# A change to a kernel

A Trainium2 kernel in raw Bass. Each change is traced through the code before it is run; then its result is given, and at the end why.

## The inputs

From the reference program:

~~~python
D_MODEL = 1024
BATCH = 1
SEQ = 512
DEPTH = 2
CTX_LEN = 256
GRID_W = 64
N_MIXERS = 2
N_CONV_LAYERS = (DEPTH + 1) // 2
N_RET_LAYERS = DEPTH // 2
CONV_WIDTH = 31
RET_HEADS = 4
RET_DK = D_MODEL // RET_HEADS
RET_DV = D_MODEL // RET_HEADS
RET_QK = RET_HEADS * RET_DK
RET_V = RET_HEADS * RET_DV
RET_IN = 2 * RET_QK + 3 * RET_V
RET_CHUNK = 128
FFN_DIM = ((8 * D_MODEL // 3 + 127) // 128) * 128
FFN_CONV_WIDTH = 3
ROPE_BASE = 10000.0
NORM_EPS = 1e-6
GN_EPS = 1e-5
kernel_name = "hybrid_conformer_retention_dit"
_drawn_inputs = setup_inputs
def setup_inputs(seed: int = 0) -> dict:
    key = jax.random.key(seed)
    ks = jax.random.split(key, 32)
    f32 = jnp.float32
    d, f = D_MODEL, FFN_DIM
    na, nb = N_CONV_LAYERS, N_RET_LAYERS
    def nrm(k, shape, scale):
        return jax.random.normal(k, shape, f32) * scale
    base_decay = jnp.asarray(np.log(-np.log(1.0 - 2.0 ** (-5.0 - np.arange(RET_HEADS)))), dtype=f32)
    return {
        "x": nrm(ks[0], (BATCH, SEQ, d), 1.0),
        "c": nrm(ks[1], (BATCH, d), 1.0),
        "ctx": nrm(ks[2], (BATCH, CTX_LEN, d), 1.0),
        "c_ctx": nrm(ks[3], (d,), 1.0),
        "ada_w": nrm(ks[4], (DEPTH, d, 6 * d), 0.5 * d ** -0.5),
        "ada_b": nrm(ks[5], (DEPTH, 6 * d), 0.01),
        "norm1_g": 1.0 + nrm(ks[6], (DEPTH, d), 0.02),
        "norm2_g": 1.0 + nrm(ks[7], (DEPTH, d), 0.02),
        "conv_pw1_w": nrm(ks[8], (na, d, 2 * d), d ** -0.5),
        "conv_pw1_b": nrm(ks[9], (na, 2 * d), 0.01),
        "conv_dw_w": nrm(ks[10], (na, CONV_WIDTH, d), CONV_WIDTH ** -0.5),
        "conv_dw_b": nrm(ks[11], (na, d), 0.01),
        "conv_ln_g": 1.0 + nrm(ks[12], (na, d), 0.02),
        "conv_ln_b": nrm(ks[13], (na, d), 0.01),
        "conv_pw2_w": nrm(ks[14], (na, d, d), d ** -0.5),
        "conv_pw2_b": nrm(ks[15], (na, d), 0.01),
        "ret_w_in": nrm(ks[16], (nb, d, RET_IN), d ** -0.5),
        "ret_w_out": nrm(ks[17], (nb, RET_V, d), RET_V ** -0.5),
        "ret_decay_f": base_decay[None, :] + nrm(ks[18], (nb, RET_HEADS), 0.01),
        "ret_decay_b": base_decay[None, :] + nrm(ks[19], (nb, RET_HEADS), 0.01),
        "ret_gn_f": 1.0 + nrm(ks[20], (nb, RET_V), 0.02),
        "ret_gn_b": 1.0 + nrm(ks[21], (nb, RET_V), 0.02),
        "ffn_w_in": nrm(ks[22], (DEPTH, d, 2 * f), d ** -0.5),
        "ffn_dw_w": nrm(ks[23], (DEPTH, FFN_CONV_WIDTH, f), FFN_CONV_WIDTH ** -0.5),
        "ffn_dw_b": nrm(ks[24], (DEPTH, f), 0.01),
        "ffn_w_out": nrm(ks[25], (DEPTH, f, d), f ** -0.5),
        "final_g": 1.0 + nrm(ks[26], (d,), 0.02),
    }
def setup_inputs(seed=0):
    import zlib
    import numpy as np
    out = dict(_drawn_inputs(seed))
    spreads = {}
    factors = {'ada_b': 2.978,
     'norm1_g': 5.068,
     'norm2_g': 6.264,
     'conv_pw1_b': 8.0,
     'conv_dw_b': 8.0,
     'conv_ln_g': 8.0,
     'conv_ln_b': 8.0,
     'conv_pw2_b': 8.0,
     'ret_gn_f': 8.0,
     'ret_gn_b': 8.0,
     'ffn_dw_b': 8.0,
     'final_g': 2.792}
    for name, (base, spread) in spreads.items():
        noise = np.random.default_rng([zlib.crc32(name.encode()), seed]).standard_normal(out[name].shape)
        drawn = base * np.exp(spread * noise) if base else spread * noise
        out[name] = __import__('jax').numpy.asarray(drawn.astype(out[name].dtype))
    for name, factor in factors.items():
        out[name] = (out[name] * factor).astype(out[name].dtype)
    return out
~~~

## The kernel

This version passes the check below. Parts that the changes do not touch are left out, as marked.

~~~python
from contextlib import ExitStack
import concourse.bass as bass
from concourse import mybir
F32 = mybir.dt.float32
F32R = mybir.dt.float32r
ALU = mybir.AluOpType
ACT = mybir.ActivationFunctionType
ds = bass.ds
P = 128
D = 1024
KT = D // P
LAT, CTX = 512, 256
TOK = LAT + CTX
LT, CT = LAT // P, CTX // P
# ... lines 15 to 18 left out
TAPS = 31
PAD = TAPS // 2
CTX_PAD = PAD + LAT + PAD + 1
CTX_OUT = CTX_PAD - PAD
OUTW = CTX_OUT + CTX
HALF = OUTW // 2
# ... lines 25 to 32 left out
RING = 4
# ... lines 34 to 36 left out
RET = FFN0 + FFN_BLOCKS
# ... lines 38 to 42 left out
PARTS_BEFORE = [sum(NORM_PARTS[:n]) for n in range(7)]
FULL = KT // 2
OUT_BANK = [0, 1, 2, 3]
def tail_uses(parts):
    return FULL + (KT - FULL) * parts
S_XT = 0
S_PW1 = S_XT + 12
S_LN = S_PW1 + 2 * KT
# ... lines 51 to 66 left out
def sq_count(norm, u, t=None):
    if u < FULL and t is None:
        return SQ_BEFORE[norm] + u + 1
    at = 0 if norm == 2 and u < FULL else (3 * FULL if norm == 2 else FULL)
    return SQ_BEFORE[norm] + at + FULL * t + u % FULL + 1
def add_count(norm, u, t=None):
    if u < FULL and t is None:
# ... lines 74 to 81 left out
FFN_DW_W = 512
GROUP = 4
FIRST_GROUPS = [0, 2, 1, 3]
EVEN_TAPS, ODD_TAPS = (TAPS + 1) // 2, TAPS // 2
DVE_EVEN = 12
# ... lines 87 to 92 stand in the diff
             ffn_w_out, final_g, eye, ages, tri_low, tri_up, rope_row, rope_col, token_cols, out):
    with ExitStack() as stack:
        def sb(name, shape, dt=F32, where=stack):
            return where.enter_context(nc.sbuf_tensor(name, shape, dt))
        def sem(name):
            return stack.enter_context(nc.semaphore(name))
        X = sb("X", [P, KT, TOK])
        H_hi = sb("H_hi", [P, KT, TOK], F32R)
        H_lo = sb("H_lo", [P, KT, TOK], F32R)
# ... lines 102 to 104 left out
        rstd = sb("rstd", [P, TOK])
# ... lines 106 to 126 left out
        with ExitStack() as ph:
# ... lines 128 to 133 left out
            odd_row = sb("odd_row", [P, 2, HALF + 1], F32, ph)
            even_row = sb("even_row", [P, 2, HALF + 1], F32, ph)
            tap_even = sb("tap_even", [P, 2, HALF + 1], F32, ph)
# ... lines 137 to 167 left out
        def conv_rows(b):
            return conv[:, b, :].rearrange("p (m f) -> p f m", f=2)
# ... lines 170 to 189 left out
        ps = stack.enter_context(nc.psum_tensor("ps", [P, 8, 512], F32))
        rstd_rows = ps[:, 4:6, :].rearrange("p a b -> p (a b)")[:, 0:TOK]
        sum_acc, even_acc = ps[:, 3, 0:HALF], ps[:, 4, 0:HALF + 1]
# ... lines 193 to 195 left out
        unit_done = sem("unit_done")
        slot_read = [sem("slot_read0"), sem("slot_read1")]
# ... lines 198 to 227 left out
        h0_lo_ready = sem("h0_lo_ready")
        sq_ready = sem("sq_ready")
        ssq_ready = sem("ssq_ready")
        sq_summed = sem("sq_summed")
        modulated = sem("modulated")
# ... lines 233 to 239 stand in the diff
        prod_added = sem("prod_added")
        conv_ready = sem("conv_ready")
        std_ready = sem("std_ready")
        rstd_ready = sem("rstd_ready")
        scaled = sem("scaled")
# ... lines 245 to 250 stand in the diff
        ln_scaled = sem("ln_scaled")
        ln_silu = sem("ln_silu")
        x_updated = sem("x_updated")
        g_first = sem("g_first")
# ... lines 255 to 279 left out
        LATS, CTXS = slice(0, LAT), slice(LAT, TOK)
        FIRST_CTX = [ps[:, 2, 0:CTX], ps[:, 6, 0:CTX]]
        def part(t):
            return slice(t * PART, (t + 1) * PART)
        def groups(both):
            return [(0, LATS), (1, CTXS)] if both else [(0, LATS)]
        def stat_bank(norm, t):
            bank = (1, 4, 5)[t] if norm < 2 else 6 + (PARTS_BEFORE[norm] + t) % 2
            return ps[:, bank, 0:PART]
# ... lines 289 to 292 left out
            return mod[:, layer, 24 * half + j, m:m + 1]
        def conv_part(j, t):
            return conv[:, j, t * PART:(t + 1) * PART] if t < 2 else conv[:, j, CTX_OUT:OUTW]
        def taps_at(layer):
# ... lines 297 to 302 stand in the diff
        def load_first(eng, m, half):
            rows = slice(half * D // 2, (half + 1) * D // 2)
            g = FIRST_GROUPS[m]
            eng.dma_start(ada_first[m][half], ada_w[0][rows, g * GROUP * P:(g + 1) * GROUP * P]
                          .rearrange("(k p) n -> p k n", p=P)).then_inc(ada_first_in[m], 16)
        @block.sync
        def _(sp):
# ... lines 310 to 334 left out
            def load(unit, r, src):
                if not (isinstance(unit, int) and unit < RING):
                    sp.wait_ge(lo_ready, unit - (RING - 1))
# ... lines 338 to 352 left out
            def load_ffn(first, layer):
                w_in, w_out = ffn_w_in[layer], ffn_w_out[layer]
                f = 0
                for n in CHUNKS:
                    load_pairs(first, w_in[:, f * P:], F, n)
                    load_cols(first + n, w_out[f * P:(f + n) * P, :], 4)
                    first += n + 4
# ... lines 360 to 366 stand in the diff
                    load(unit, unit % RING, pw2_w[0][:, col:col + P])
            def load_group(m):
                layer, g = (m % 2, m // 2 - 2 + (4 if m % 2 == 0 else 0)) if m < 20 else (1, m - 12)
                for half in range(2):
                    sp.wait_ge(ada_done, 2 * m - 1 + half)
                    rows = slice(half * D // 2, (half + 1) * D // 2)
# ... lines 373 to 388 left out
            for h in range(HEADS):
                for part in range(5):
                    for u in range(2):
                        unit = 2 * (RET + 5 * h + part) + u
                        load(unit, unit % RING, ret_w_in[0][:, part * D + h * DH + u * P:part * D + h * DH + (u + 1) * P])
            load_cols(RET_OUT, ret_w_out[0], KT // 2)
            load_ffn(FFN1, 1)
            for t in range(2):
                for jj in range(KT // 2):
                    n = 4 * t + jj
                    sp.wait_ge(slot_read[n % 2], (S_OUT + n) // 2 + 1)
# ... lines 400 to 404 left out
        def _(pool):
            nc.gpsimd.memset(mean_of[:], 1.0 / D).then_inc(filled, 1)
# ... lines 407 to 413 left out
            for half in range(2):
                load_first(pool, 2, half)
            for half in range(2):
                pool.wait_ge(ada_done, 1 + half)
# ... lines 418 to 443 stand in the diff
            for h in range(HEADS):
                if h == 0:
                    pool.wait_ge(h_lo_ready, KT * PARTS_BEFORE[4])
                    for dst, src in ((iota, ages), (tlow, tri_low), (tup, tri_up)):
# ... lines 448 to 454 left out
        def _(pe):
            def mm(o, a, b, first, last):
                return nc.tensor.matmul(o, a, b, start=first, stop=last, skip_group_check=True)
            def slot_free(s, half):
                p = s % 2
                if half is None:
# ... lines 461 to 467 stand in the diff
                    for k in range(k0, kt if k1 is None else k1):
                        if ready is not None and n == 0:
                            pe.wait_ge(ready[0], ready[1] + (k + 1))
# ... lines 471 to 476 stand in the diff
            def slot(p, bank):
                return ps[:, 3 * p + bank, :]
            def pair_block(blk, q, s, half, src, both, ready):
                slot_free(s, half)
                for h in range(2):
                    streams = [(slot(s % 2, h), LATS)]
                    if both:
                        streams.append((slot(s % 2, 2)[:, h * CTX:(h + 1) * CTX], CTXS))
                    unit_product(2 * blk + h, 2 * q + h, KT, src, streams, ready)
            def sum_squares(norm, t):
# ... lines 487 to 489 left out
                mm(stat_bank(norm, t), mean_of[:], rstd[:, part(t)], True, True).then_inc(sq_summed, 1)
# ... lines 491 to 498 left out
            def first_two(blk, s, kt, src, both, ready):
                streams = [[(ps[:, u, :], LATS)] + ([(FIRST_CTX[u], CTXS)] if both else []) for u in range(2)]
                slot_free(s, None)
                for u in range(2):
                    unit_product(2 * blk + u, u, kt, src, streams[u], ready, None, 0, kt - 1)
                for u in range(2):
                    unit_product(2 * blk + u, u, kt, src, streams[u], ready, unit_done, kt - 1)
            def out_phase(blk, s, kt, src, both, ready):
                first_two(blk, s, kt, src, both, ready)
                for i in range(2):
                    for u in range(4):
                        if i == 0 and u < 2:
                            continue
                        slot_free(s + u, s // 2 + 2 * i + u // 2)
                        streams = [(slot((s + u) % 2, 0), LATS)] + \
                            ([(slot((s + u) % 2, 2)[:, 0:CTX], CTXS)] if both else [])
                        unit_product(2 * blk + 4 * i + u, u, kt, src, streams, ready)
            def part_slot_free(s, n):
                if n < 2:
                    slot_free(s + n, None)
                elif n >= 6:
                    pe.wait_ge(slot_read[(s + n) % 2], (s + n) // 2 - 2)
# ... lines 521 to 529 left out
            def retention_out(blk, s, norm):
                src, early = (y_hi, y_lo), KT - 2
                streams = [[(ps[:, OUT_BANK[u], :], LATS)] for u in range(FULL)]
# ... lines 533 to 544 left out
            def out_phase_norm(blk, s, kt, src, both, ready, norm):
                first_two(blk, s, kt, src, both, ready)
                for u in range(2, FULL):
                    slot_free(s + u, None)
                    streams = [(slot((s + u) % 2, 0), LATS)] + \
# ... lines 550 to 566 left out
            def ada_transposes(m):
# ... lines 568 to 570 left out
                for t in range(GROUP):
                    o = nc.tensor.transpose(ps[:, 7, t * P:(t + 1) * P], ada_row(m)[:, t * P:(t + 1) * P], ident[:])
                o.then_inc(ada_T, 1)
            def token_transposes(t):
                pe.wait_ge(tokens_in[t], 32)
                for jj in range(KT // 2):
                    s = S_XT + 4 * t + jj
                    slot_free(s, None)
                    for a in range(2):
                        for tt in range(2):
                            m = nc.tensor.transpose(slot(s % 2, 0)[:, a * PART + tt * P:a * PART + (tt + 1) * P],
# ... lines 582 to 586 left out
            def par_transposes(blocks, bank):
                for n, (j, rows) in enumerate(blocks):
                    m = nc.tensor.transpose(ps[:, bank, n * P:n * P + rows], prow[0:rows, j, :], ident[0:rows, 0:rows])
# ... lines 590 to 595 left out
            mm(ps[:, 4, :], mean_of[:], flat_sq[:, LATS], True, True)
            mm(ps[:, 5, 0:CTX], mean_of[:], flat_sq[:, CTXS], True, True).then_inc(rows_ready, 1)
            pe.wait_ge(silu_c_ready, 2)
            pe.wait_ge(par_ready, 1)
            ada_products(0)
            pe.wait_ge(tap_rows, 16 * 4)
            par_transposes([(2, 128), (3, 120), (4, 66), (5, 66)], 1)
            ada_transposes(0)
# ... lines 604 to 611 stand in the diff
            ada_products(2)
            first_block(0, 2, 4)
            ada_transposes(2)
            pe.wait_ge(par_ready, 2)
            first_block(1, 0, 1)
# ... lines 617 to 621 left out
            ada_products(4)
            first_block(1, KT // 2, KT)
            ada_transposes(4)
            ada_products(5)
# ... lines 626 to 637 stand in the diff
                    ada_transposes(4 * i + (2 * q + 4))
                    ada_products(4 * i + (2 * q + 5))
            pw1_body(0)
            with pe.Fori(1, KT // 2) as i:
# ... lines 642 to 644 left out
            for j in range(KT):
# ... lines 646 to 650 left out
                pe.wait_ge(conv_ready, j + 1)
                mm(slot(0, 0), mean_of[:], conv[:, j, 0:LAT], j == 0, j == KT - 1)
                m = mm(slot(0, 2)[:, 0:CTX], mean_of[:], conv[:, j, CTX_OUT:OUTW], j == 0, j == KT - 1)
# ... lines 654 to 659 left out
            src = (H_hi, H_lo)
            for t in range(3):
                for i in range(4):
                    n = 4 * t + i
                    part_slot_free(S_PW2, n)
                    unit_product(2 * PW2 + i, i, KT, src, [(slot(n % 2, n // 2 % 3)[:, 0:PART], part(t))],
                                 (h_lo_ready, KT * (PARTS_BEFORE[1] + t)), unit_done if t == 2 else part_done)
# ... lines 667 to 671 left out
            def ffn(blk, s, layer, both):
                norm = 2 + 2 * layer
                last = 2 if both else 1
                H = (H_hi, H_lo)
# ... lines 676 to 721 left out
            def context_state(h, s):
                slot_free(s + 3, None)
                pe.wait_ge(slot_read[0], (s + 2) // 2 + 1)
# ... lines 725 to 731 left out
            for h in range(HEADS):
# ... lines 733 to 751 left out
                if h == 0:
                    pe.wait_ge(h_lo_ready, h_at + 3 * KT)
                    token_major(blk, toks2(1)).then_inc(unit_done, 2)
                blk += 1
                slot_free(s + 2, None)
                token_major(blk, toks4(0) + toks2(0)).then_inc(unit_done, 2)
# ... lines 758 to 769 left out
                for d in range(2):
                    blk += 1
                    slot_free(s + 4 + 2 * d, None)
                    token_major(blk, toks4(0)).then_inc(unit_done, 2)
# ... lines 774 to 776 left out
                    for i in range(LT):
                        o = ps[:, 3 + i // 2, (i % 2) * DH:(i % 2 + 1) * DH]
                        js = range(0, i + 1) if d == 0 else range(i, LT)
                        for n, j in enumerate(js):
                            at = sum((LT - a) if d == 0 else (a + 1) for a in range(j)) + (i - j if d == 0 else i)
# ... lines 782 to 800 left out
        def _(act):
            A = nc.scalar.activation
            def split_hi(unit, r):
                if isinstance(unit, int):
                    if unit >= UNITS:
                        return
                    act.wait_ge(raw_ready[r], 16 * (unit // RING + 1))
                    if unit >= RING:
                        act.wait_ge(unit_done, unit - (RING - 1))
                A(w_hi[:, r, :], w_raw[:, r, :], ACT.Copy).then_inc(hi_ready, 1)
            def split_hi_at(base, i, off):
                unit = base + off
                if isinstance(i, int):
                    return split_hi(unit + 4 * i, unit % RING)
                act.wait_ge(raw_ready[unit % RING], 16 * i + 16 * (unit // RING + 1))
                act.wait_ge(unit_done, 4 * i + (unit - (RING - 1)))
                A(w_hi[:, unit % RING, :], w_raw[:, unit % RING, :], ACT.Copy).then_inc(hi_ready, 1)
            def bank(p, b):
                return ps[:, 3 * p + b, :]
            def square(norm, u, w, t=None):
# ... lines 821 to 826 left out
                A((rstd if u == 0 else sq[:, u % 2])[:, cols], X[:, u, cols], ACT.Square).then_inc(sq_ready, 1)
            def root(norm, t):
                act.wait_ge(sq_summed, PARTS_BEFORE[norm] + t + 1)
                A(rstd[:, part(t)], stat_bank(norm, t), ACT.Sqrt, bias=eps[:, 0:1]).then_inc(std_ready, 1)
            def norm_hi(norm, t, tiles):
                n_at = KT * (PARTS_BEFORE[norm] + t)
                def hi(j):
                    b = norm_buf[j % 4][:, part(t)]
                    if norm == 1:
                        act.wait_ge(modulated, KT * t + j + 1)
                        A(H_hi[:, j, part(t)], b, ACT.Copy).then_inc(h_hi_ready, 1)
                    else:
                        A(H_hi[:, j, part(t)], b, ACT.Identity, bias=shift(norm, t, j)).then_inc(h_hi_ready, 1)
# ... lines 840 to 851 left out
            def ada_copy(m):
                act.wait_ge(ada_done, 2 * m + 2)
                if not isinstance(m, int) or m:
                    act.wait_ge(ada_T, m)
                A(ada_row(m), ps[:, 6, :], ACT.Copy).then_inc(ada_row_ready, 1)
# ... lines 857 to 861 left out
            for s in range(S_PW1):
                t, jj = s // 4, s % 4
                if s == 8:
                    act.wait_ge(par_ready, 1)
                    for v in range(2):
                        A(silu_c[:, :, v], par[:, C_COL + 8 * v:C_COL + 8 * v + 8], ACT.Silu).then_inc(silu_c_ready, 1)
                act.wait_ge(xT_done, s + 1)
                A(X[:, 2 * jj:2 * jj + 2, part(t)], bank(s % 2, 0).rearrange("p (a n) -> p a n", a=2), ACT.Copy) \
                    .then_inc(slot_read[s % 2], 1)
            act.wait_ge(tok_var, 2)
            A(tok_rstd[:], tok_mv[:, :, 1], ACT.Sqrt, bias=eps[:, 0:1]).then_inc(tok_std, 1)
            ada_copy(0)
            ada_copy(1)
            split_hi(0, 0)
            def first_hi(j):
                act.wait_ge(mod_ready, 2 if j < KT // 2 else 4)
                act.wait_ge(xn_ready, j + 1)
                for m, toks in groups(True):
                    a = A(H_hi[:, j, toks], xn(j, toks), ACT.Identity, scale=gain[:, 0, 0, j, m:m + 1],
                          bias=mod[:, 0, j, m:m + 1])
# ... lines 882 to 884 left out
            split_hi(1, 1)
            ada_copy(2)
            ada_copy(3)
            split_hi(2, 2)
# ... lines 889 to 926 stand in the diff
            def center_squares(t):
                for j in range(KT):
                    if t == 0 or j < KT - 1:
                        act.wait_ge(centered, (0, 8, 15)[t] + j + 1)
                    else:
                        act.wait_ge(slot_read[t - 1], S_LN // 2 + 1)
                    if j >= 4:
                        act.wait_ge(stat_used, 7 * t + j - 3)
                    A(norm_buf[j % 4][:, part(t)], conv_part(j, t), ACT.Square).then_inc(stat_sq, 1)
# ... lines 936 to 942 left out
            def gated(p, both, gates, bias=None, lat=None, ctx=None):
                for m, toks in groups(both):
                    if m == 0:
                        src = bank(p, 0) if lat is None else ps[:, lat, :]
                    else:
                        src = bank(p, 2)[:, 0:CTX] if ctx is None else ctx
                    a = A(tmp[:, p, toks], src, ACT.Identity,
                          scale=gates[m], bias=0.0 if bias is None else bias[m])
                a.then_inc(slot_read[p], 1)
            def gated_part(p, b, t, gates, bias=None):
                A(tmp[:, p, part(t)], bank(p, b)[:, 0:PART], ACT.Identity, scale=gates[t // 2],
                  bias=0.0 if bias is None else bias[t // 2]).then_inc(slot_read[p], 1)
            def out_phase(blk, s, x_at, both, layer, gate_at):
                for i in range(2):
                    for u in range(4):
                        p = u % 2
                        split_hi_at(2 * blk, i, u + 3)
                        act.wait_ge(unit_done, 4 * i + (2 * blk + u + 1))
# ... lines 961 to 964 left out
            def by_parts(unit, first, s, x_at, e0, parts, layer, gate_at, norm, done_at, beside, bias=False):
                for t in range(parts):
                    for i in range(4):
# ... lines 968 to 970 left out
                        if t == parts - 1:
                            act.wait_ge(unit_done, unit + i + 1)
# ... lines 973 to 999 left out
            def out_phase_norm(blk, s, x_at, both, layer, gate_at, norm):
                for u in range(FULL):
                    p = u % 2
                    split_hi(2 * blk + u + 3, (u + 3) % RING)
                    act.wait_ge(unit_done, 2 * blk + u + 1)
# ... lines 1005 to 1022 left out
            def ffn(blk, s, layer, both, x_at):
                f = 0
                for c_no, n in enumerate(CHUNKS):
                    act.wait_ge(x_updated, x_at)
                    def pairs(i):
                        for q in range(2):
# ... lines 1029 to 1032 left out
                            act.wait_ge(unit_done, 4 * i + (2 * blk + 2 * q + 2))
# ... lines 1034 to 1041 left out
                            A(tmp[:, q, 0:w], tmp[:, q, 0:w], ACT.Silu).then_inc(g_silu, 1)
                            act.wait_ge(slot_read[q], i + (s // 2 + 1))
                            A(mid_hi[:, ds(2 * i + q, 1), 0:w], m32[:, q:q + 1, 0:w], ACT.Copy).then_inc(mid_hi_ready, 1)
# ... lines 1045 to 1057 left out
            A(ngam[:], decay_log[:], ACT.Exp).then_inc(lg_step, 1)
# ... lines 1059 to 1063 left out
            def y_parts(h):
                act.wait_ge(yT_done, h + 1)
                for f in range(2):
                    A(y_hi[:, 2 * h + f, :], ps[:, 6 + f, :], ACT.Copy).then_inc(y_hi_ready, 1)
            for h in range(HEADS):
# ... lines 1069 to 1075 left out
                A(decay[:, 1, :], decay[:, 1, :], ACT.Exp, scale=ngam[:, ab[1]]).then_inc(decay_exp, 1)
# ... lines 1077 to 1081 left out
                act.wait_ge(unit_done, 2 * (blk + 2) + 2)
                A(V[:].rearrange("p a b -> p (a b)"), ps[:, 0:2, :].rearrange("p a b -> p (a b)"), ACT.Copy)
                act.wait_ge(rot_step, 15 * h + 15)
                A(vctx.rearrange("p a b -> p (a b)"), ps[:, 2, :], ACT.Copy).then_inc(slot_read[0], 1)
# ... lines 1086 to 1088 left out
                A(state[:].rearrange("p d f v -> p (d f v)"), ps[:, 3:5, :].rearrange("p a b -> p (a b)"),
                  ACT.Copy).then_inc(slot_read[1], 1)
                act.wait_ge(score_read, LT * (h + 1))
                A(decay[:, 0, :], iota[:], ACT.Exp, scale=lgam[:, ab[0]], bias=lgam[:, ab[0]])
                A(decay[:, 1, :], iota[:], ACT.Exp, scale=ngam[:, ab[1]], bias=lgam512[:, ab[1]]).then_inc(decay_exp, 1)
                for d in range(2):
                    act.wait_ge(unit_done, 2 * (blk + 3 + d) + 2)
                    if 2 * h + d >= 1:
                        act.wait_ge(y_step, 3 * h + d)
                    A(gate.rearrange("p a b -> p (a b)"), ps[:, 0:2, :].rearrange("p a b -> p (a b)"), ACT.Silu) \
                        .then_inc(slot_read[0], 1)
# ... lines 1100 to 1106 left out
                    A(gn_mv[:, :, 1], gn_mv[:, :, 1], ACT.Sqrt, bias=eps[:, 1:2]).then_inc(gn_std, 1)
# ... lines 1108 to 1110 left out
            for n in range(8):
# ... lines 1112 to 1116 left out
                A(otok[:, 2 * t:2 * t + 2, 2 * jj * P:2 * (jj + 1) * P],
                  bank(p, 0).rearrange("p (t n) -> p t n", t=2), ACT.Copy).then_inc(slot_read[p], 1)
        @block.vector
        def _(dve):
            v = nc.vector
            def bank(p, b):
                return ps[:, 3 * p + b, :]
            def split_lo(unit, r):
                if isinstance(unit, int) and unit >= UNITS:
                    return
                dve.wait_ge(hi_ready, unit + 1)
                v.tensor_tensor(w_lo[:, r, :], w_raw[:, r, :], w_hi[:, r, :].bitcast(F32), ALU.subtract) \
                    .then_inc(lo_ready, 1)
            def recip(norm, t):
                g = PARTS_BEFORE[norm] + t
                dve.wait_ge(std_ready, g + 1)
                v.reciprocal(rstd[:, part(t)], rstd[:, part(t)]).then_inc(rstd_ready, 1)
                dve.wait_ge(rstd_ready, g + 1)
            def add_squares(norm, u, w, t=None):
# ... lines 1136 to 1140 left out
                v.tensor_tensor(rstd[:, cols], rstd[:, cols], sq[:, u % 2, cols], ALU.add).then_inc(ssq_ready, 1)
# ... lines 1142 to 1170 left out
            def ada_sum(m, layer, g):
                dve.wait_ge(ada_T, m + 1)
                v.tensor_reduce(mod[:, layer, GROUP * g:GROUP * (g + 1), :],
                                ps[:, 7, :].rearrange("p (t j c) -> p t c j", j=4, c=32)[:, :, 0:2, :],
                                mybir.AxisListType.X, ALU.add).then_inc(mod_sum, 1)
            def modulation(m, layer, t0, t1, at):
# ... lines 1177 to 1181 left out
                dve.wait_ge(mod_ready, at)
# ... lines 1183 to 1187 left out
            def first_modulation(m, half):
# ... lines 1189 to 1192 left out
                v.tensor_tensor(cols, cols, rows.unsqueeze(3).to_broadcast([P, 2, GROUP, 2]), ALU.add).then_inc(mod_ready, 1)
# ... lines 1194 to 1198 left out
            def first_shifted(j):
                if j >= 4:
                    dve.wait_ge(h0_lo_ready, j - 3)
# ... lines 1202 to 1205 left out
            def first_lo(j):
                dve.wait_ge(h0_shifted, j + 1)
                dve.wait_ge(h0_hi_ready, j + 1)
                v.tensor_tensor(H_lo[:, j, :], norm_buf[j % 4], H_hi[:, j, :].bitcast(F32), ALU.subtract) \
                    .then_inc(h0_lo_ready, 1)
# ... lines 1211 to 1216 left out
            for t in range(6):
                if t % 2 == 0:
                    dve.wait_ge(tokens_in[t // 2], 32)
                if t == 4:
                    dve.wait_ge(par_T, 1)
                    v.tensor_copy(par[:, 0:244], ps[:, 6, 0:244]).then_inc(par_ready, 1)
# ... lines 1223 to 1230 left out
            v.tensor_tensor(tok_rstd[:], tok_mv[:, :, 0], tok_mv[:, :, 0], ALU.mult).then_inc(tok_var, 1)
            dve.wait_ge(tok_var, 1)
            v.tensor_tensor(tok_mv[:, :, 1], tok_mv[:, :, 1], tok_rstd[:], ALU.add).then_inc(tok_var, 1)
# ... lines 1234 to 1237 left out
            for t in range(6):
                o = v.tensor_scalar(flat_sq[:, t * P:(t + 1) * P], ident[:], tok_rstd[:, t:t + 1], float(D),
                                    ALU.mult, ALU.mult)
            o.then_inc(diag_ready, 1)
            for p in range(2):
                dve.wait_ge(slot_read[p], S_PW1 // 2)
            dve.wait_ge(rows_ready, 1)
            for j in range(KT):
                v.tensor_tensor(xn(j), X[:, j, :], rstd_rows, ALU.mult).then_inc(xn_ready, 1)
                if j == 5:
                    dve.wait_ge(par_T, 2)
                    v.tensor_copy(par[:, 256:504], ps[:, 1, 0:248])
                    for layer in range(DEPTH):
                        o = v.tensor_copy(par[:, FFN_DW_W + P * layer:FFN_DW_W + P * layer + 66],
                                          ps[:, 1, 256 + P * layer:256 + P * layer + 66])
# ... lines 1253 to 1258 left out
            split_lo(0, 0)
            first_tiles(range(KT // 2))
            split_lo(1, 1)
            ada_sum(2, 0, FIRST_GROUPS[2])
            split_lo(2, 2)
# ... lines 1264 to 1266 left out
            dve.wait_ge(h0_lo_ready, KT)
            for b in upad:
                for lo, hi in ((0, PAD // 2), (PAD // 2 + LAT // 2, CTX_PAD // 2), (CTX_PAD // 2 + CTX // 2, PHASE + 1)):
                    o = v.memset(b.rearrange("p (f m) -> p f m", f=2)[:, :, lo:hi], 0.0)
            o.then_inc(padded, 1)
            pairs = par[:, DW_W:DW_W + 2 * ODD_TAPS * KT].rearrange("p (j f b) -> p j f b", f=2, b=KT)
            v.tensor_tensor(sum_w[:, 0:ODD_TAPS * KT].rearrange("p (j b) -> p j b", b=KT), pairs[:, :, 0, :], pairs[:, :, 1, :],
# ... lines 1274 to 1282 stand in the diff
                    w = sum_w[:, KT * j + b:KT * j + b + 1]
                else:
                    w = par[:, DW_W + KT * 2 * j + b:DW_W + KT * 2 * j + b + 1]
                if j:
                    dve.wait_ge(tap_done, sum_done(b, j - 1))
                if j == 0:
                    v.tensor_scalar(sum_acc, frm, w, sum_w[:, ODD_TAPS * KT + b:ODD_TAPS * KT + b + 1],
                                    ALU.mult, ALU.add).then_inc(tap_done, 1)
                elif j < EVEN_TAPS - 1:
                    v.scalar_tensor_tensor(sum_acc, frm, w, sum_acc, ALU.mult, ALU.add).then_inc(tap_done, 1)
                else:
                    if b >= 2:
                        dve.wait_ge(conv_ready, b - 1)
                    v.scalar_tensor_tensor(tap_sum[:, b % 2, :], frm, w, sum_acc, ALU.mult, ALU.add)                         .then_inc(slot_read[1], 1)
                    dve.wait_ge(slot_read[1], S_PW1 // 2 + b + 1)
            def even_tap(b, j):
                frm = even_in(b, j, HALF + 1)
                w = par[:, DW_W + KT * 2 * j + b:DW_W + KT * 2 * j + b + 1]
# ... lines 1301 to 1307 stand in the diff
                    if b >= 2:
                        dve.wait_ge(conv_ready, b - 1)
                    v.scalar_tensor_tensor(tap_even[:, b % 2, :], frm, w, even_acc, ALU.mult, ALU.add)                         .then_inc(even_ready, 1)
                    dve.wait_ge(even_ready, b + 1)
# ... lines 1312 to 1346 stand in the diff
            v.tensor_tensor(pw2_gb[:], mod[:, 0, 16:24, :], two(par[:, PW2_B:PW2_B + KT]), ALU.mult) \
                .then_inc(mod_ready, 1)
            def center(t):
                for j in range(KT):
                    last = j == KT - 1
                    mean = bank(0, 0)[:, part(t)] if t < 2 else bank(0, 2)[:, 0:PART]
                    v.tensor_tensor(conv_part(j, t), conv_part(j, t), mean, ALU.subtract) \
                        .then_inc(slot_read[t - 1] if last and t else centered, 1)
# ... lines 1355 to 1359 left out
            dve.wait_ge(slot_read[0], S_LN // 2 + 1)
            dve.wait_ge(slot_read[1], S_LN // 2 + 1)
# ... lines 1362 to 1365 left out
            def residual(s, x_at, i, u, both, col):
                w = TOK if both else LAT
                p = (s + u) % 2
                if isinstance(i, int) and i == 0:
                    dve.wait_ge(slot_read[p], (s + u) // 2 + 1)
                else:
                    dve.wait_ge(slot_read[p], 2 * i + ((s + u) // 2 + 1))
                row = X[:, col, 0:w]
                if not isinstance(col, int):
                    row = row.rearrange("p a b -> p (a b)")
                v.tensor_tensor(row, row, tmp[:, p, 0:w], ALU.add).then_inc(x_updated, 1)
            def residual_part(s, x_at, e, u, t):
                p = (s + e) % 2
                dve.wait_ge(slot_read[p], (s + e) // 2 + 1)
                v.tensor_tensor(X[:, u, part(t)], X[:, u, part(t)], tmp[:, p, part(t)], ALU.add).then_inc(x_updated, 1)
            def out_phase(blk, s, x_at, both):
                with dve.Fori(0, 2) as i:
                    for u in range(4):
                        split_lo(4 * i + (2 * blk + u + 3), (u + 3) % RING)
# ... lines 1385 to 1463 left out
            def ffn(blk, s, layer, both, x_at):
# ... lines 1465 to 1467 left out
                for c_no, n in enumerate(CHUNKS):
                    def pairs(i):
                        for q in range(2):
# ... lines 1471 to 1477 left out
                            streams = [(bank(q, 1), 0, LAT)] + ([(bank(q, 2)[:, CTX:], LAT, CTX)] if both else [])
                            for b, t0, m in streams:
                                v.scalar_tensor_tensor(t[:, t0 + 1:t0 + m], b[:, 0:m - 1], wt[0], t[:, t0 + 1:t0 + m],
                                                       ALU.mult, ALU.add).then_inc(g_taps, 1)
                            for n_s, (b, t0, m) in enumerate(streams):
                                dve.wait_ge(g_taps, 2 * steps * i + (t_at + n_s + 1))
                                v.scalar_tensor_tensor(t[:, t0:t0 + m - 1], b[:, 1:m], wt[1], t[:, t0:t0 + m - 1],
                                                       ALU.mult, ALU.add).then_inc(g_taps, 1)
# ... lines 1486 to 1489 left out
                            o.then_inc(slot_read[q], 1)
# ... lines 1491 to 1508 left out
            v.tensor_scalar(lgam[:], ngam[:], -1.0, None, ALU.mult).then_inc(lg_step, 1)
            def grid(ap, parts=slice(0, P)):
                return ap[parts].rearrange("p (r c) -> p r c", c=GRID_W)
            def rotate(p, dst, scale, n, frees=None):
                for f in range(2):
# ... lines 1514 to 1521 left out
                    v.scalar_tensor_tensor(grid(cosd), grid(src), scale, cs[0], ALU.mult, ALU.mult).then_inc(rot_step, 1)
                    for a in range(2):
                        to, frm = slice(64 * a, 64 * a + 64), slice(64 - 64 * a, 128 - 64 * a)
                        o = v.scalar_tensor_tensor(grid(rot, to), grid(src, frm), scale, cs[1][to], ALU.mult, ALU.mult)
                        if f == 1 and a == 1 and frees is not None:
                            o.then_inc(slot_read[p], 1)
                            dve.wait_ge(slot_read[p], frees)
# ... lines 1529 to 1531 left out
                    v.tensor_tensor(dst[:, f, :], cosd, rot, ALU.add).then_inc(rot_step, 1)
# ... lines 1533 to 1537 left out
            for h in range(HEADS):
# ... lines 1539 to 1549 left out
                dve.wait_ge(unit_done, 2 * blk + 2)
# ... lines 1551 to 1561 left out
                dve.wait_ge(unit_done, 2 * (blk + 1) + 2)
# ... lines 1563 to 1569 left out
                o.then_inc(slot_read[1], 1)
                split_lo(u + 7, (u + 7) % RING)
                split_lo(u + 8, (u + 8) % RING)
                for j in range(LT):
# ... lines 1574 to 1580 left out
                    v.tensor_tensor(scores[:, 1, at1:at1 + (j + 1) * P], b[:, 0:(j + 1) * P],
                                    decay[:, 1, LAT - (j + 1) * P:], ALU.mult).then_inc(score_read, 1)
# ... lines 1583 to 1587 left out
                for d in range(2):
# ... lines 1589 to 1595 left out
                    dve.wait_ge(slot_read[0], (s + 4 + 2 * d) // 2 + 1)
# ... lines 1597 to 1617 left out
                    o.then_inc(slot_read[1], 1)
                    dve.wait_ge(slot_read[1], (s + 5 + 2 * d) // 2 + 1)
                    dve.wait_ge(gate_ready, n + 1)
                    if d == 0:
                        v.tensor_tensor(y_tok, y_tok, gate, ALU.mult).then_inc(y_step, 1)
                    else:
                        v.tensor_tensor(dst, dst, gate, ALU.mult).then_inc(y_step, 1)
                        dve.wait_ge(y_step, 3 * h + 2)
                        v.tensor_tensor(y_tok, y_tok, dst, ALU.add).then_inc(y_step, 1)
# ... lines 1627 to 1636 left out
def shape_constants():
# ... lines 1638 to 1646 left out
    col = np.stack([p, p + LAT - P, CTX - 1 - p, CTX - 1 - P - p, p, p + P], axis=1).astype(f)
# ... lines 1648 to 1670 left out
~~~

## The check

Each version is built for the chip and then run in the instruction-level simulator with its race detector on. The run must end, and the outputs must be finite and agree with the reference within bounds. A version can fail by a data race, a semaphore race, a deadlock, NaN or inf, wrong values, a read of memory that it has not written, or a refusal by the build. The simulator fills memory that was never written with NaN and refuses most reads of bytes that still belong to an earlier tile.

## Change 1, to the kernel above

~~~diff
--- before.py
+++ after.py
@@ -87,6 +87,7 @@
 ACT_EVEN = EVEN_TAPS - DVE_EVEN
 PRODS = ODD_TAPS + ACT_EVEN
 DVE_STEPS = DVE_EVEN + EVEN_TAPS
+LEAD = EVEN_TAPS - DVE_EVEN
 PROD_RING = 4
 def backbone(nc, x, c, ctx_tok, c_ctx, ada_w, ada_b, norm1_g, norm2_g, pw1_w, pw1_b, dw_w, dw_b, ln_g, ln_b,
              pw2_w, pw2_b, ret_w_in, ret_w_out, decay_f, decay_b, gn_f, gn_b, ffn_w_in, ffn_dw_w, ffn_dw_b,
@@ -233,7 +234,6 @@
         padded = sem("padded")
         prod_ready = sem("prod_ready")
         even_ready = sem("even_ready")
-        even_added = sem("even_added")
         row_step = sem("row_step")
         sum_w_ready = sem("sum_w_ready")
         both_ready = sem("both_ready")
@@ -245,6 +245,7 @@
         h_hi_ready = sem("h_hi_ready")
         h_lo_ready = sem("h_lo_ready")
         sig_ready = sem("sig_ready")
+        value_lat_done = sem("value_lat_done")
         tap_done = sem("tap_done")
         mu_summed = sem("mu_summed")
         centered = sem("centered")
@@ -297,6 +298,8 @@
             return 4 * FT * layer
         def first_squares(t, n):
             return (sq if n % 2 == 0 else tmp)[:, :, part(t)]
+        def add_at(b, n):
+            return (PRODS - 2) * b + n - (1 if n < ACT_EVEN else 2)
         def xn(j, cols=slice(0, TOK)):
             return conv[:, j, cols]
         block = stack.enter_context(nc.Block())
@@ -360,7 +363,7 @@
                     f += n
             def load_conv(unit):
                 if unit < 2 * KT:
-                    col = unit // 2 * P + unit % 2 * D
+                    col = unit // 2 * P + (1 - unit % 2) * D
                     load(unit, unit % RING, pw1_w[0][:, col:col + P])
                 else:
                     col = (unit - 2 * KT) * P
@@ -418,26 +421,25 @@
                 load_first(pool, 3, half)
             for b in range(KT):
                 p = b % 2
-                for n in range(2, PRODS):
-                    at = (PRODS - 2) * b + n - 2
+                for n in range(PRODS):
+                    if n in (0, ACT_EVEN):
+                        continue
+                    at = add_at(b, n)
                     pool.wait_ge(prod_ready, PRODS * b + n + 1)
                     if at:
                         pool.wait_ge(prod_added, at)
-                    odd = n < ODD_TAPS + 1
+                    odd = n > ACT_EVEN
                     row = odd_row[:, p, 0:HALF] if odd else even_row[:, p, :]
                     w = HALF if odd else HALF + 1
                     nc.gpsimd.tensor_tensor(row, row, prod[:, at % PROD_RING, 0:w], ALU.add).then_inc(prod_added, 1)
                 pool.wait_ge(prod_added, (PRODS - 2) * (b + 1))
                 pool.wait_ge(even_ready, b + 1)
-                nc.gpsimd.tensor_tensor(even_row[:, p, :], even_row[:, p, :], tap_even[:, p, :], ALU.add) \
+                nc.gpsimd.tensor_tensor(conv_rows(b)[:, 0, :], tap_even[:, p, 0:HALF], odd_row[:, p, 0:HALF], ALU.add) \
                     .then_inc(row_step, 1)
-                pool.wait_ge(row_step, 3 * b + 1)
-                nc.gpsimd.tensor_tensor(conv_rows(b)[:, 0, :], even_row[:, p, 0:HALF], odd_row[:, p, 0:HALF], ALU.add) \
+                pool.wait_ge(row_step, 2 * b + 1)
+                nc.gpsimd.tensor_tensor(odd_row[:, p, 0:HALF], odd_row[:, p, 0:HALF], tap_even[:, p, 1:HALF + 1], ALU.add) \
                     .then_inc(row_step, 1)
-                pool.wait_ge(row_step, 3 * b + 2)
-                nc.gpsimd.tensor_tensor(odd_row[:, p, 0:HALF], odd_row[:, p, 0:HALF], even_row[:, p, 1:HALF + 1], ALU.add) \
-                    .then_inc(row_step, 1)
-                pool.wait_ge(row_step, 3 * b + 3)
+                pool.wait_ge(row_step, 2 * b + 2)
                 pool.wait_ge(slot_read[1], S_PW1 // 2 + b + 1)
                 nc.gpsimd.tensor_tensor(conv_rows(b)[:, 1, :], tap_sum[:, p, :], odd_row[:, p, 0:HALF], ALU.subtract) \
                     .then_inc(conv_ready, 1)
@@ -461,7 +463,7 @@
                     half = s // 2
                 if not (isinstance(half, int) and half < 1):
                     pe.wait_ge(slot_read[p], half)
-            def unit_product(unit, r, kt, src, streams, ready=None, done=unit_done, k0=0, k1=None):
+            def unit_product(unit, r, kt, src, streams, ready=None, done=unit_done, k0=0, k1=None, first_done=None):
                 s_hi, s_lo = src
                 pe.wait_ge(lo_ready, unit + 1)
                 for n, (o, toks) in enumerate(streams):
@@ -471,6 +473,8 @@
                         a_hi, a_lo = w_hi[:, r, k * P:(k + 1) * P], w_lo[:, r, k * P:(k + 1) * P]
                         for a, b in ((a_hi, s_hi), (a_hi, s_lo), (a_lo, s_hi)):
                             m = mm(o, a, b[:, k, toks], k == 0 and a is a_hi and b is s_hi, k == kt - 1 and a is a_lo)
+                    if n == 0 and first_done is not None:
+                        m.then_inc(first_done, 1)
                 if done is not None:
                     m.then_inc(done, 1)
                 return m
@@ -604,8 +608,9 @@
             ada_products(1)
             ada_transposes(1)
             def first_block(h, k0, k1):
-                streams = [(slot(0, h), LATS), (ps[:, 2 + h, 0:CTX], CTXS)]
-                unit_product(h, h, KT, (H_hi, H_lo), streams, (h0_lo_ready, 0), unit_done if k1 == KT else None, k0, k1)
+                streams = [(slot(0, 1 - h), LATS), (ps[:, 3 - h, 0:CTX], CTXS)]
+                unit_product(h, h, KT, (H_hi, H_lo), streams, (h0_lo_ready, 0), unit_done if k1 == KT else None, k0, k1,
+                             value_lat_done if h and k1 == KT else None)
             for p in range(2):
                 pe.wait_ge(slot_read[p], S_PW1 // 2)
             first_block(0, 0, 2)
@@ -626,12 +631,16 @@
             def pw1_body(i):
                 for q in range(2):
                     b = 2 * i + q
-                    pe.wait_ge(slot_read[0], b + S_PW1 // 2)
                     if isinstance(i, int) and b == 0:
                         continue
                     for h in range(2):
+                        if h == 0:
+                            pe.wait_ge(sig_ready, b)
+                        else:
+                            pe.wait_ge(slot_read[0], b + S_PW1 // 2)
                         unit_product(4 * i + (2 * q + h), 2 * q + h, KT, (H_hi, H_lo),
-                                     [(slot(0, h), LATS), (slot(0, 2)[:, h * CTX:(h + 1) * CTX], CTXS)])
+                                     [(slot(0, 1 - h), LATS), (slot(0, 2)[:, (1 - h) * CTX:(2 - h) * CTX], CTXS)],
+                                     first_done=value_lat_done if h else None)
                         if h == 0:
                             ada_transposes(4 * i + (2 * q + 3))
                             ada_products(4 * i + (2 * q + 4))
@@ -889,38 +898,49 @@
             for j in range(KT // 2, KT):
                 first_hi(j)
             act.wait_ge(h0_lo_ready, KT)
-            def products(b):
-                act.wait_ge(slot_read[0], S_PW1 // 2 + b + 1)
-                if b >= 2:
-                    act.wait_ge(conv_ready, b - 1)
-                for n in range(PRODS):
-                    at = (PRODS - 2) * b + n - 2
-                    odd = n == 0 or 2 <= n < ODD_TAPS + 1
-                    j = (n if n == 0 else n - 1) if odd else DVE_EVEN + (0 if n == 1 else n - ODD_TAPS)
+            def products(b, ns):
+                for n in ns:
+                    odd = n >= ACT_EVEN
+                    j = n - ACT_EVEN if odd else DVE_EVEN + n
                     col = DW_W + KT * (2 * j + (1 if odd else 0)) + b
                     w = par[:, col:col + 1]
                     frm = odd_in(b, j, HALF) if odd else even_in(b, j, HALF + 1)
-                    if n < 2:
+                    if n in (0, ACT_EVEN):
                         dst = odd_row[:, b % 2, 0:HALF] if odd else even_row[:, b % 2, :]
                     else:
+                        at = add_at(b, n)
                         dst = prod[:, at % PROD_RING, 0:HALF if odd else HALF + 1]
                         if at >= PROD_RING:
                             act.wait_ge(prod_added, at - PROD_RING + 1)
-                    if n == 0:
+                    if n == ACT_EVEN:
                         a = A(dst, frm, ACT.Identity, scale=w, bias=par[:, DW_B + b:DW_B + b + 1])
                     else:
                         a = A(dst, frm, ACT.Copy, scale=w)
                     a.then_inc(prod_ready, 1)
-            for b in range(KT):
-                split_hi(2 * b + 3, (2 * b + 3) % RING)
-                ada_copy(2 * b + 4)
-                split_hi(2 * b + 4, (2 * b + 4) % RING)
-                act.wait_ge(unit_done, 2 * b + 2)
+            def gates(b):
+                act.wait_ge(unit_done, 2 * b + 1)
+                if b:
+                    act.wait_ge(slot_read[0], S_PW1 // 2 + b)
                 bias = par[:, PW1_B + KT + b:PW1_B + KT + b + 1]
                 A(rstd[:, LATS], bank(0, 1), ACT.Sigmoid, bias=bias)
                 A(rstd[:, CTXS], bank(0, 2)[:, CTX:] if b else ps[:, 3, 0:CTX], ACT.Sigmoid, bias=bias).then_inc(sig_ready, 1)
+            ada_copy(4)
+            gates(0)
+            for b in range(KT):
+                act.wait_ge(slot_read[0], S_PW1 // 2 + b + 1)
+                if b >= 2:
+                    act.wait_ge(conv_ready, b - 1)
+                products(b, range(0, 6))
                 ada_copy(2 * b + 5)
-                products(b)
+                split_hi(2 * b + 3, (2 * b + 3) % RING)
+                products(b, range(6, 11))
+                if b + 1 < KT:
+                    gates(b + 1)
+                products(b, range(11, 15))
+                if b + 1 < KT:
+                    ada_copy(2 * b + 6)
+                split_hi(2 * b + 4, (2 * b + 4) % RING)
+                products(b, range(15, PRODS))
             ada_copy(20)
             split_hi(2 * PW2 + 3, 3)
             ada_copy(21)
@@ -1274,9 +1294,9 @@
                             ALU.add).then_inc(sum_w_ready, 1)
             v.tensor_scalar(sum_w[:, ODD_TAPS * KT:], par[:, DW_B:DW_B + KT], 2.0, None, ALU.mult).then_inc(sum_w_ready, 1)
             def sum_done(b, j):
-                return (DVE_STEPS - 2) * b + (2 * j + 1 if j < DVE_EVEN else DVE_EVEN + j)
+                return (DVE_STEPS - 2) * b + (j + 1 if j < LEAD else 2 * j + 1 - LEAD)
             def even_done(b, j):
-                return (DVE_STEPS - 2) * b + 2 * j + 2
+                return (DVE_STEPS - 2) * b + 2 * j + LEAD + 2
             def sum_tap(b, j):
                 frm = both_phases[:, j:j + HALF]
                 if j < ODD_TAPS:
@@ -1301,7 +1321,8 @@
                 if j:
                     dve.wait_ge(tap_done, even_done(b, j - 1))
                 if j == 0:
-                    v.tensor_scalar(even_acc, frm, w, None, ALU.mult).then_inc(tap_done, 1)
+                    dve.wait_ge(prod_added, add_at(b, ACT_EVEN - 1) + 1)
+                    v.scalar_tensor_tensor(even_acc, frm, w, even_row[:, b % 2, :], ALU.mult, ALU.add).then_inc(tap_done, 1)
                 elif j < DVE_EVEN - 1:
                     v.scalar_tensor_tensor(even_acc, frm, w, even_acc, ALU.mult, ALU.add).then_inc(tap_done, 1)
                 else:
@@ -1312,35 +1333,40 @@
             def taps(b, js):
                 for j in js:
                     sum_tap(b, j)
-                    if j < DVE_EVEN:
-                        even_tap(b, j)
+                    if j >= LEAD:
+                        even_tap(b, j - LEAD)
             for b in range(KT):
-                split_lo(2 * b + 3, (2 * b + 3) % RING)
-                split_lo(2 * b + 4, (2 * b + 4) % RING)
                 dve.wait_ge(sig_ready, b + 1)
                 if b == 0:
                     dve.wait_ge(padded, 1)
                 if b >= 2:
                     dve.wait_ge(prod_ready, PRODS * (b - 1))
                 bias = par[:, PW1_B + b:PW1_B + b + 1]
-                ctx_g = bank(0, 2)[:, 0:CTX]
+                ctx_v = bank(0, 2)[:, 0:CTX]
                 def in_phases(ap):
                     return ap.rearrange("p (m f) -> p m f", f=2)
                 def out_phases(first, n):
                     return phases(b)[:, :, first // 2:first // 2 + n // 2].rearrange("p f m -> p m f")
+                dve.wait_ge(value_lat_done, b + 1)
                 v.scalar_tensor_tensor(out_phases(PAD, LAT), in_phases(bank(0, 0)), bias, in_phases(rstd[:, LATS]),
                                        ALU.add, ALU.mult)
-                v.scalar_tensor_tensor(out_phases(CTX_PAD, CTX), in_phases(ctx_g), bias, in_phases(rstd[:, CTXS]),
+                dve.wait_ge(unit_done, 2 * b + 2)
+                v.scalar_tensor_tensor(out_phases(CTX_PAD, CTX), in_phases(ctx_v), bias, in_phases(rstd[:, CTXS]),
                                        ALU.add, ALU.mult).then_inc(slot_read[0], 1)
                 dve.wait_ge(slot_read[0], S_PW1 // 2 + b + 1)
                 if b == 0:
                     dve.wait_ge(sum_w_ready, 2)
                 v.tensor_tensor(both_phases[:], phases(b)[:, 0, 0:QW], phases(b)[:, 1, 0:QW], ALU.add).then_inc(both_ready, 1)
                 dve.wait_ge(both_ready, b + 1)
+                taps(b, range(0, 3))
                 ada_sum(4 + 2 * b, 0, 4 + b)
-                taps(b, range(8))
+                taps(b, range(3, 7))
+                split_lo(2 * b + 3, (2 * b + 3) % RING)
+                taps(b, range(7, 12))
                 ada_sum(5 + 2 * b, 1, b)
-                taps(b, range(8, EVEN_TAPS))
+                taps(b, range(12, 14))
+                split_lo(2 * b + 4, (2 * b + 4) % RING)
+                taps(b, range(14, EVEN_TAPS))
             ada_sum(20, 1, 8)
             split_lo(2 * PW2 + 3, 3)
             modulation(18, 0, 16, 48, 4)
~~~

### Trace

1. Hunks in order.
 - `LEAD` = 16 − 12 = 4. `even_added` is removed and `value_lat_done` is added. `add_at` numbers the Pool adds.
 - `load_conv` swaps the columns, so even units carry the gate half (+D) and odd units the value half.
 - Pool: `even_row` is no longer added to `tap_even`; `row_step` rises 2 per block instead of 3.
 - `unit_product` gains `first_done`, an increment after the first stream.
 - `first_block` and `pw1_body` go gate first: bank 1, then bank 0; context in bank 3 or 2. The wait before the gate product becomes `sig_ready`.
 - ACT: even products come first, and `gates(b + 1)` moves into block b.
 - DVE: even taps lag by `LEAD`, start from `even_row`, and the splits move.

2. Constants: HALF = 392, EVEN_TAPS = 16, ODD_TAPS = 15, ACT_EVEN = 4, PRODS = 19, DVE_STEPS = 28. `add_at(b, n)` gives 17b + 0, 1, 2 for n = 1, 2, 3 and 17b + 3 … 17b + 16 for n = 5 … 18. That is 17 adds, matching `(PRODS - 2) * (b + 1)`. ACT and Pool use the same number for the ring slot `at % PROD_RING`, and ACT waits `prod_added, at - PROD_RING + 1`. The ring agrees.

3. Are the tap counts right? The increments are sums 0..14 and evens 0..10, 26 per block. Sum j ≥ 4 stands at j + (j − 4) + 1 = 2j − 3, which is `2 * j + 1 - LEAD`. Even j' follows sum j' + 4 and stands at 2j' + 6, which is `2 * j + LEAD + 2`. Even 10 stands at 26. The last sum (j = 15) waits for 25 and the last even (11) for 26. All agree.

4. Does DVE read `even_row` before it is complete? `dve.wait_ge(prod_added, add_at(b, ACT_EVEN - 1) + 1)` waits for 17b + 3, the third even add, and Pool chains its adds by `prod_added`. ACT rewrites that parity only after `conv_ready, b - 1`, which follows Pool's wait on `even_ready`. Shapes are both HALF + 1, and the instruction takes one SBUF tensor and one SBUF pointer scalar. Pool's new sums read `tap_even[..., 0:HALF]` and `[..., 1:HALF + 1]`, which now contain the ACT even taps. `row_step` 2b + 1 and 2b + 2 match two increments. The arithmetic holds.

5. Columns and banks. Unit 0 is the gate and goes to `slot(0, 1)` and bank 3; `gates(0)` reads `bank(0, 1)` and `ps[:, 3, 0:CTX]`. Unit 1 is the value, in banks 0 and 2, which DVE reads as `bank(0, 0)` and `ctx_v`. For b ≥ 1 the gate context is bank 2 columns 256..511 and the value context columns 0..255. The names agree. `sum_acc` in bank 3 is first written after `sig_ready` 1, so the gate context has been read.

6. Is bank 1 free for the earlier gate product? It held parameter transposes that DVE copies at j == 5, and `pe.wait_ge(par_ready, 2)` now comes after `first_block(0, 0, 2)`. That product waits `lo_ready` 1, given by `split_lo(0, 0)`, which DVE issues after those copies. The Trainium skill gives VectorE a strict FIFO queue, so `lo_ready` 1, raised by the later instruction, covers the earlier copies; the route closes here.

7. Deadlock, middle block b = 3. PE order: gate 6, transposes 9, products 10, value 7, transposes 10, products 11, gate 8. Gate 8 needs `lo_ready` 9, from `split_lo(8)` in DVE block 2, and `sig_ready` 4. ACT in block 3 runs products 0..5, `ada_copy(11)` (after value 7), `split_hi(9)` (`unit_done` 6), then `gates(4)`, which needs gate 8. Value 9 needs `split_lo(9)` in DVE block 3, after tap 6, hence `prod_added` 54, available from early products. `ada_sum(10)` needs transposes 10, before gate 8. No cycle shows. At b = 7 the guarded `gates` and `ada_copy` stop, and `ada_copy(20)` follows. At b = 0, `ada_copy(4)` precedes `gates(0)`, as its PE product does.

8. `value_lat_done` rises once in `first_block(1, KT // 2, KT)` and once per later value unit, so `b + 1` is exact. The two increments sit on different matmuls, since there are two streams. DVE reads bank 0 while PE writes the value context into bank 2: different banks, no clash.

9. `rstd`: `gates(b)` waits `slot_read[0], S_PW1 // 2 + b`, given by the DVE context read of block b − 1. The overwrite is ordered.

10. Is bank 2 ordered between PE and its readers? Take b = 3. PE gate 6 is issued after `pe.wait_ge(sig_ready, 3)`, meaning `gates(2)` is finished. DVE's value read of block 2 follows that `sig_ready` and gives `slot_read`; nothing makes gate 6 wait for it. Gate 6 also needs `lo_ready` 7, from `split_lo(6)` in DVE block 1, again before the block 2 value read. The ada transposes between lean on DVE work of block 1 or earlier as far as printed. So PE writes bank 2 columns 256..511 while DVE may read bank 2 columns 0..255.

11. The same question for ACT. Value 7 waits `slot_read[0]` 3 + S_PW1 // 2 and `lo_ready` 8. `gates(3)` waits `unit_done` 7 (gate 6) and that same `slot_read`. After them, PE writes bank 2 columns 0..255 and ACT reads bank 2 columns 256..511, with neither waiting for the other. ACT stands behind five products after `split_hi(7)`, while PE has 24 latent matmuls first, so an overlap is plausible on some schedules.

12. Does this damage bytes? The columns are disjoint, and the first matmul's `start` clears written-bits, not data, after the other group has finished; values alone would survive. The Trainium skill's PSUM page states that two engines on one bank and quadrant at once raise `PSUM_COLLISION`, even at disjoint columns. Formerly PE waited `slot_read[0]` before both halves and ACT waited `unit_done` 2b + 2, so both pairs were ordered. The change drops both.

13. Weighing: counts, columns, ring and liveness hold. The one fault found is the unordered sharing of bank 2, first met when gate 2 of block 1 is written against DVE's block 0 context read, and again by value 3 against `gates(1)`. It depends on the detector working by bank rather than by byte; a byte-level one would let the version through. The forecast is a PSUM bank conflict, with real doubt.

Verdict before the run: it fails with a data race (chance of passing: 42 in 100).

### Result

The version failed with a data race.

~~~text
PsumBankConflict: PSUM bank conflict (core 0): PE WRITE(ps) and the earlier DVE READ(ps) both use PSUM bank 2, partitions 0-31, and nothing orders them: the earlier instruction is DVE instruction #84 and engine PE is only synchronized with DVE instructions through #74.
Prior Instruction I-12052 : DVE TensorScalarPtr wait:S[unit_done]>=2 out=[dt.float32@tmp_set+271:[[1536, 128], [1, 128], [409, 2]]] in=[dt.float32@ps_set+1024:[[4096, 128], [1, 256]], dt.float32@par_set+128:[[768, 128], [1, 1]], dt.float32@rstd_set+512:[[768, 128], [1, 256]]] op0=AluOpType.add reverse0=False op1=AluOpType.mult reverse1=False apply_transpose=False is_tensor_scalar_addr=False is_scalar_tensor_tensor=True is_tensor_tensor_scan=False negate_second_output=False  update:S[slot_read0]++1
Current Instruction I-1673 :  PE Matmult out=[dt.float32@ps_set+1280:[[4096, 128], [1, 256]]] in=[dt.float32r@H_hi_set+512:[[6144, 128], [1, 256]], dt.float32r@w_hi_set+2048:[[4096, 128], [1, 128]]] start_tensor_calc=True stop_tensor_calc=False tile_size=(128, 128) tile_position=(0, 0) 
~~~

## Trying a fix

Steps 10, 11 and 13 found it. PE instruction I-1673 writes unit 2's context at `ps` 1280; DVE #84 reads 1024, same bank 2, and PE knows DVE only through #74. Each context stream needs its neighbour's reader: `slot_read[0]` for the gate, `sig_ready` for the value.

~~~diff
--- before.py
+++ after.py
@@ -464,8 +464,11 @@
                 if not (isinstance(half, int) and half < 1):
                     pe.wait_ge(slot_read[p], half)
-            def unit_product(unit, r, kt, src, streams, ready=None, done=unit_done, k0=0, k1=None, first_done=None):
+            def unit_product(unit, r, kt, src, streams, ready=None, done=unit_done, k0=0, k1=None, first_done=None,
+                             second_after=None):
                 s_hi, s_lo = src
                 pe.wait_ge(lo_ready, unit + 1)
                 for n, (o, toks) in enumerate(streams):
+                    if n == 1 and second_after is not None:
+                        pe.wait_ge(second_after[0], second_after[1])
                     for k in range(k0, kt if k1 is None else k1):
                         if ready is not None and n == 0:
@@ -641,5 +644,6 @@
                         unit_product(4 * i + (2 * q + h), 2 * q + h, KT, (H_hi, H_lo),
                                      [(slot(0, 1 - h), LATS), (slot(0, 2)[:, (1 - h) * CTX:(2 - h) * CTX], CTXS)],
-                                     first_done=value_lat_done if h else None)
+                                     first_done=value_lat_done if h else None,
+                                     second_after=(sig_ready, b + 1) if h else (slot_read[0], b + S_PW1 // 2))
                         if h == 0:
                             ada_transposes(4 * i + (2 * q + 3))
~~~

The gate context now follows the DVE context read of block b − 1, and the value context follows `gates(b)`, so both bank 2 pairs are ordered while the latent streams keep their early start. No count changes. The new risk is a cycle: `gates(b)` stands in ACT block b − 1 and needs only gate b, and the DVE read needs only value b − 1, so none shows. Left-out lines or another fault hidden behind this one are the remaining doubt. Chance of passing: 84 in 100.

The patched version passed the check.

The run confirms that both bank 2 pairs pass together under the detector; neither new wait was run alone, and the patched version was not run on a chip. The patch cures the fault. It gives up letting the gate context product overlap the DVE context read, and the value context product overlap `gates(b)`. The forecast's "needs only gate b" is false: for b ≥ 1, `gates(b)` also has `act.wait_ge(slot_read[0], S_PW1 // 2 + b)` and stands behind `products(b - 1, range(6, 11))` in ACT block b − 1. Its clause that the DVE read needs only value b − 1 is false too: that read also stands behind `dve.wait_ge(sig_ready, b + 1)`, with the DVE block number as `b`, and behind the taps of the block before, and from block 2 on behind a wait on `prod_ready`.

## Why change 1 failed

The rule comes from the message and the Trainium skill's PSUM page: two engines on one PSUM bank and quadrant must be ordered, whatever the columns. Before the change, `pe.wait_ge(slot_read[0], b + S_PW1 // 2)` stood ahead of both halves, and ACT waited for both products. A chip would be harmed when the accesses overlap: the page reports collisions and wrong reads even at disjoint columns.

The trace in hindsight. The forecast was right. Steps 10 and 13 decided it, naming gate 2 of block 1 against DVE's block 0 context read, the reported pair.

Step 4 is false: "one SBUF tensor and one SBUF pointer scalar". The new instruction takes two tensors, `frm` and `even_row`, plus the scalar `w`.

Step 12 is false for a chip: "values alone would survive". The PSUM page says colliding readers mostly get wrong data.

The result settles step 13's doubt: for two engines on one PSUM bank and quadrant, disjoint columns do not satisfy the detector. Step 11's second pair, value 3 against `gates(1)`, was not reported; the patched version orders it with `sig_ready`. Step 10's remark on the ada transposes rested on left-out lines, and the message bears it out for the reported pair.

To carry over. When a change moves or weakens a wait around a PSUM access, list every access by another engine to the same bank and quadrant, read or write, at any column, and check that some chain of waits still orders each pair.
